# A change to a kernel

A Trainium2 kernel in Tile. Each change is traced through the code before it is run; then its result is given, and at the end why.

## The inputs

From the reference program:

~~~python
D_MODEL = 2048
BATCH = 1
SEQ = 256
DEPTH = 1
HEAD_DIM = 64
N_HEADS_SWA = 16
N_KV_SWA = 2
N_HEADS_FOX = 16
WINDOW = 128
BLOCK = 128
D_FF = 5632
CONV_WIDTH = 3
EPS = 1e-6
D_SWA = N_HEADS_SWA * HEAD_DIM
D_KV_SWA = N_KV_SWA * HEAD_DIM
D_FOX = N_HEADS_FOX * HEAD_DIM
D_MIX = D_SWA + D_FOX
D_IN = D_SWA + 2 * D_KV_SWA + 3 * D_FOX + N_HEADS_FOX
kernel_name = "hymba_swa_sink_fox_alibi_convffn"
_drawn_inputs = setup_inputs
def setup_inputs(seed: int = 0) -> dict:
    key = jax.random.key(seed)
    ks = jax.random.split(key, 17)
    f32 = jnp.float32
    nrm = lambda k, shape, s: jax.random.normal(k, shape, f32) * s
    gain = lambda k, n: 1.0 + 0.05 * jax.random.normal(k, (DEPTH, n), f32)
    return {
        "x": jax.random.normal(ks[0], (BATCH, SEQ, D_MODEL), f32),
        "pre_mix_g": gain(ks[1], D_MODEL),
        "w_in": nrm(ks[2], (DEPTH, D_MODEL, D_IN), D_MODEL ** -0.5),
        "b_forget": 2.0 + 0.5 * jax.random.normal(ks[3], (DEPTH, N_HEADS_FOX), f32),
        "sinks": nrm(ks[4], (DEPTH, N_HEADS_SWA), 1.0),
        "grp_swa_g": gain(ks[5], D_SWA),
        "grp_fox_g": gain(ks[6], D_FOX),
        "w_out": nrm(ks[7], (DEPTH, D_MIX, D_MODEL), D_MIX ** -0.5),
        "post_mix_g": gain(ks[8], D_MODEL),
        "pre_ffn_g": gain(ks[9], D_MODEL),
        "w_up": nrm(ks[10], (DEPTH, D_MODEL, 2 * D_FF), D_MODEL ** -0.5),
        "conv_w": nrm(ks[11], (DEPTH, CONV_WIDTH, 2 * D_FF), CONV_WIDTH ** -0.5),
        "conv_b": nrm(ks[12], (DEPTH, 2 * D_FF), 0.02),
        "w_down": nrm(ks[13], (DEPTH, D_FF, D_MODEL), D_FF ** -0.5),
        "post_ffn_g": gain(ks[14], D_MODEL),
    }
def setup_inputs(seed=0):
    import zlib
    import numpy as np
    out = dict(_drawn_inputs(seed))
    spreads = {}
    factors = {'conv_b': 3.541}
    for name, (base, spread) in spreads.items():
        noise = np.random.default_rng([zlib.crc32(name.encode()), seed]).standard_normal(out[name].shape)
        drawn = base * np.exp(spread * noise) if base else spread * noise
        out[name] = __import__('jax').numpy.asarray(drawn.astype(out[name].dtype))
    for name, factor in factors.items():
        out[name] = (out[name] * factor).astype(out[name].dtype)
    return out
~~~

## The kernel

This version passes the check below. Parts that the changes do not touch are left out, as marked.

~~~python
from contextlib import ExitStack
import concourse.bass as bass
import concourse.tile as tile
from concourse import mybir
from concourse._compat import with_exitstack
from concourse.masks import make_identity
F32 = mybir.dt.float32
F32R = mybir.dt.float32r
BF16 = mybir.dt.bfloat16
AF = mybir.ActivationFunctionType
ALU = mybir.AluOpType
AX = mybir.AxisListType
PSUM = bass.MemoryType.PSUM
DRAM = bass.MemoryType.DRAM
P = 128
S = 256
D = 2048
DFF = 5632
H = 16
KT = D // P
EPS = 1e-6
NEG = -1e30
FHALF = 22
HOLD = 3
FAST = (0, 2, 4, 6)
@with_exitstack
def hybrid_layer(ctx: ExitStack, tc: tile.TileContext, x, pre_mix_g, w_in, b_forget, sinks,
# ... lines 28 to 31 left out
    xf, of = x[0], out[0]
    w_in, w_out, w_up, w_down = w_in[0], w_out[0], w_up[0], w_down[0]
    conv_w = conv_w[0]
    const = ctx.enter_context(tc.tile_pool(name="const", bufs=1))
    main = ctx.enter_context(tc.tile_pool(name="main", bufs=1))
    wp = ctx.enter_context(tc.tile_pool(name="wp", bufs=4))
    small = ctx.enter_context(tc.tile_pool(name="small", bufs=4))
    ps = ctx.enter_context(tc.tile_pool(name="ps", bufs=1, space=PSUM))
    ctx.enter_context(tc.manual_schedule(engines={mybir.EngineType.PE}))
    def bank(tag="acc"):
        return ps.tile([P, 512], F32, tag=tag, bufs=4, name="bank_" + tag)
    now, todo = [0], {}
    def tick():
        now[0] += 1
        for f in todo.pop(now[0], []):
            f()
    def later(n, f):
        todo.setdefault(now[0] + n, []).append(f)
    UNIT = 1024
    WB = 5
    def w_load(src, a, c, pin=False):
        raw = wp.tile([P, UNIT], F32, tag="raw", bufs=5, name="raw")
        i = sp.dma_start(raw[:, :a * c].rearrange("p (a c) -> p a c", a=a), src)
        if pin:
            tc.keep_in_program_order(i)
        return raw, a, c
    LOW = 56
    def w_parts(n, keep=None, still=False):
        if keep and keep[0] is None:
            return keep[1]
        if keep:
            return [keep[0].tile([P, UNIT], F32R, tag="h" + x, bufs=keep[1], name="w" + x)[:, :n]
                    for x in ("hi", "lo")]
        hi = wp.tile([P, UNIT], F32R, tag="whi", bufs=WB, name="whi")
        lo = wp.tile([P, UNIT + 128], F32R, tag="wlo", bufs=WB, name="wlo")
        c = LOW if still else 0
        return [hi[:, :n], lo[:, c:c + n]]
    def w_high(unit, keep=None, still=False):
        raw, a, c = unit
        n = a * c
        hi, lo = w_parts(n, keep, still)
        act.copy(hi, raw[:, :n])
        def low():
            dve.tensor_tensor(lo, raw[:, :n], hi.bitcast(F32), op=ALU.subtract)
        return [x.rearrange("p (a c) -> p a c", a=a) for x in (hi, lo)], low
    def w_split(unit, pin=False, keep=None, begun=None, between=None, still=False):
        raw, a, c = unit
        n = a * c
# ... lines 80 to 92 left out
    def w_unit(src, a, c, keep=None):
        return w_split(w_load(src, a, c), keep=keep)
    def w_rows(w, k0, a, c0, c):
        return w[k0 * P:(k0 + a) * P, c0:c0 + c].rearrange("(a p) c -> p a c", p=P)
    ident = const.tile([P, P], F32, tag="ident", name="ident")
    make_identity(nc, ident)
    ones = const.tile([P, P], F32, tag="ones", name="ones")
    pool.memset(ones, 1.0)
    mhalf = const.tile([P, 1], F32, tag="mhalf", name="mhalf")
    pool.memset(mhalf, -0.5)
    const.tile([P, 120], F32, tag="room", name="room_c")
    small.tile([P, 112], F32, tag="room", bufs=1, name="room_s")
    gpre = const.tile([16, P], F32, tag="gpre", name="gpre")
    act.dma_start(gpre, pre_mix_g.rearrange("o (a p) -> (o a) p", p=P))
    x_in = main.tile([P, 2, D], F32, tag="x", name="x_in")
    xv = xf.rearrange("(t p) c -> p t c", p=P)
    first = [[], []]
    head = wp.tile([P, UNIT], F32, tag="raw", bufs=5, name="raw")
    for i in range(2):
        cs = slice(i * 256, (i + 1) * 256)
        tc.keep_in_program_order(sp.dma_start(x_in[:, :, cs], xv[:, :, cs]))
        tc.keep_in_program_order(
            sp.dma_start(head[:, i * 512:(i + 1) * 512].rearrange("p (a c) -> p a c", a=2),
                         w_rows(w_in, i * 2, 2, 1024, 256)))
    first[0].append((head, 4, 256))
    first[1].append(w_load(w_rows(w_in, 0, 4, 0, 256), 4, 256, True))
    def first_load(c):
        cs = slice(c * 512, (c + 1) * 512)
        tc.keep_in_program_order(sp.dma_start(x_in[:, :, cs], xv[:, :, cs]))
        for i, c0 in enumerate((1024, 0)):
            first[i].append(w_load(w_rows(w_in, c * 4, 4, c0, 256), 4, 256, True))
    first_load(1)
    junk = const.tile([P, 512], BF16, tag="junk", bufs=1, name="junk")
    dve.memset(junk, 0.0)
    warm = bank()
    def warm_up(n):
        for i in range(n):
            pe.matmul(warm, junk[:, 0:P], junk, start=True, stop=True)
    warm_up(6)
    gcol = const.tile([P, 48], F32, tag="gcol", name="gcol")
    gb = bank("att")
    pe.transpose(gb[:, :16], gpre, ident[:16, :16])
    act.copy(gcol[:, 0:16], gb[:, :16])
    def rstd_of(ssq, n, out_tag):
        v = small.tile([P, 1], F32, tag="rv", name="rv")
        dve.tensor_scalar(v, ssq, 1.0 / n, EPS, op0=ALU.mult, op1=ALU.add)
        r = small.tile([P, 1], F32, tag=out_tag, bufs=2, name=out_tag)
        pool.tensor_tensor(r, v, mhalf, op=ALU.pow)
        return r
    hT = main.tile([P, KT, 512], F32R, tag="hT", name="hT")
    def to_T(srcs, t0, n, g0, pin=False):
        for part in range(2):
            for kt, tb in srcs:
                hi = hT[:, kt, t0:t0 + n]
                gk = gcol[:, g0 + kt:g0 + kt + 1]
                if part == 0:
                    i = act.activation(hi, tb, AF.Copy, scale=gk)
                else:
                    i = dve.scalar_tensor_tensor(hT[:, kt, 256 + t0:256 + t0 + n], tb, gk,
                                                 hi.bitcast(F32), op0=ALU.mult, op1=ALU.subtract)
                if pin:
                    tc.keep_in_program_order(i)
    def diag_of(r):
        dg = small.tile([P, P], F32, tag="diag", bufs=2, name="diag")
        dve.tensor_scalar(dg, ident, r, None, op0=ALU.mult)
        return dg
    def row_of(dgs, bk):
        for t, dg in enumerate(dgs):
            pe.matmul(bk[:, t * P:(t + 1) * P], ones, dg, start=True, stop=True)
        return bk[:, 0:256]
    def unit_T(parts, u, banks, ticks=True, halves=False):
        hi, lo = parts
        def high(a):
            kt = u * 4 + a
            for m, b in enumerate(banks):
                pe.matmul(b, hi[:, a, m * P:(m + 1) * P], hT[:, kt, :], start=(kt == 0),
                          stop=(kt == KT - 1))
        def low(a):
            for m, b in enumerate(banks):
                pe.matmul(b[:, 256:512], lo[:, a, m * P:(m + 1) * P],
                          hT[:, u * 4 + a, 0:256], start=False, stop=False)
        high(0)
        high(1)
        if halves:
            low(0)
            low(1)
        high(2)
        if ticks:
            tick()
        for a in range(2 if halves else 0, 4):
            low(a)
        high(3)
        if ticks:
            tick()
    def proj_T(w, c0, banks):
        for v in (0, 2):
            parts = [w_split(w_load(w_rows(w, u * 4, 4, c0, 256), 4, 256), still=True)
                     for u in (v, v + 1)]
            steps = [(u, a) for u in range(2) for a in range(4)]
            def high(u, a):
                kt = (v + u) * 4 + a
                for m, b in enumerate(banks):
                    pe.matmul(b, parts[u][0][:, a, m * P:(m + 1) * P], hT[:, kt, :],
                              start=(kt == 0), stop=(kt == KT - 1))
            def low(u, a):
                for m, b in enumerate(banks):
                    pe.matmul(b[:, 256:512], parts[u][1][:, a, m * P:(m + 1) * P],
                              hT[:, (v + u) * 4 + a, 0:256], start=False, stop=False)
            for n, (u, a) in enumerate(steps[:-1]):
                high(u, a)
                if n in (2, 5):
                    tick()
            for n, (u, a) in enumerate(steps):
                low(u, a)
                if n == 4:
                    tick()
            high(*steps[-1])
            tick()
    def proj_T4(w, c0, banks):
        parts = {}
        def get(*us):
            for u in us:
                parts[u] = w_split(w_load(w_rows(w, u * 4, 4, c0, 256), 4, 256), still=True)
        def high(kt):
            u, a = divmod(kt, 4)
            for m, b in enumerate(banks):
                pe.matmul(b, parts[u][0][:, a, m * P:(m + 1) * P], hT[:, kt, :],
                          start=(kt == 0), stop=(kt == KT - 1))
        def low(kt):
            u, a = divmod(kt, 4)
            for m, b in enumerate(banks):
                pe.matmul(b[:, 256:512], parts[u][1][:, a, m * P:(m + 1) * P],
                          hT[:, kt, 0:256], start=False, stop=False)
        get(0, 1)
        for kt in range(8):
            high(kt)
        for kt in range(8):
            low(kt)
        tick()
        get(2, 3)
        for kt in range(8, 16):
            low(kt)
        for kt in range(8, 16):
            high(kt)
    def mm3(b, lhs, t, hi, lo, cols, first, last):
        h, l = lhs[:, t * P:(t + 1) * P], lhs[:, 256 + t * P:256 + (t + 1) * P]
        for i, (a, r) in enumerate(((h, hi), (h, lo), (l, hi))):
            pe.matmul(b, a, r[:, cols], start=(first and i == 0), stop=(last and i == 2))
    def split(hi, lo, src):
        act.copy(hi, src)
        dve.tensor_tensor(lo, src, hi.bitcast(F32), op=ALU.subtract)
    with tc.tile_pool(name="mixp", bufs=1) as mp:
        oT = [mp.tile([P, 512], F32R, tag="oT", bufs=16, name=f"oT{j}") for j in range(16)]
        sqs = mp.tile([P, 2, S], F32, tag="sqs", name="sqs")
        att = tc.tile_pool(name="att", bufs=1)
        ap = att.__enter__()
        rpre, dpre = [], []
        sqx = [small.tile([P, 4], F32, tag=f"sqx{t}", bufs=1, name=f"sqx{t}") for t in range(2)]
        def x_part(c, k2s, tag="att"):
            srcs = []
            for k2 in k2s:
                for j in range(2):
                    if tag == "acc" or j == 0:
                        tb = bank(tag)
                    kt = c * 4 + k2 * 2 + j
                    for t in range(2):
                        pe.transpose(tb[:, j * 256 + t * P:j * 256 + (t + 1) * P],
                                     x_in[:, t, kt * P:(kt + 1) * P], ident)
                    srcs.append((kt, tb[:, j * 256:(j + 1) * 256]))
            to_T(srcs, 0, 256, 0, True)
        squares = [(c, t) for c in range(4) for t in range(2)]
        def x_square(n):
            for _ in range(n):
                c, t = squares.pop(0)
                tc.keep_in_program_order(
                    act.activation(junk, x_in[:, t, c * 512:(c + 1) * 512], AF.Square,
                                   accum_out=sqx[t][:, c:c + 1]))
        scr = main.tile([P, 2 * D], F32, tag="y", name="scr")
        rowk, rowq, dist, u0, u1 = (scr[:, i * 256:(i + 1) * 256] for i in range(5))
        rot = [0]
        def scratch():
            rot[0] += 1
            i = 6 + rot[0] % 10
            return scr[:, i * 256:(i + 1) * 256]
        def rows_pre():
            rb = row_of(dpre, bank("att"))
            dve.tensor_copy(rowk, rb)
            act.activation(rowq, rb, AF.Copy, scale=0.125)
        begun = w_parts(UNIT, still=True)
        tc.keep_in_program_order(dve.tensor_copy(begun[0][:, 0:512], head[:, 0:512]))
        x_part(0, (0,), "acc")
        bkv = [bank("att"), bank("att")]
        bq0 = [bank(), bank()]
        for u in range(4):
            if u:
                parts = w_split(first[0][u], True, still=True)
            else:
                parts = w_split(first[0][u], True, begun=begun,
                                between=lambda: x_part(0, (1,), "acc"))
            if u < 2:
                first_load(u + 2)
            unit_T(parts, u, bkv, False, u == 0)
            if u:
                x_square((2, 3, 2)[u - 1])
            parts = w_split(first[1][u], True, still=True)
            if u == 0:
                x_square(1)
            if u < 3:
                x_part(u + 1, (0, 1))
            else:
                for t in range(2):
                    st = small.tile([P, 1], F32, tag="st", name="st")
                    dve.tensor_reduce(st, sqx[t], axis=AX.X, op=ALU.add)
                    rpre.append(rstd_of(st, D, f"rpre{t}"))
                    dpre.append(diag_of(rpre[t]))
                later(2, rows_pre)
            unit_T(parts, u, bq0)
        gst = const.tile([32, P], F32, tag="gst", name="gst")
        sp.dma_start(gst[0:16, :], pre_ffn_g.rearrange("o (a p) -> (o a) p", p=P))
        sp.dma_start(gst[16:24, :], grp_swa_g.rearrange("o (a p) -> (o a) p", p=P))
        sp.dma_start(gst[24:32, :], grp_fox_g.rearrange("o (a p) -> (o a) p", p=P))
        bfb = const.tile([P, H], F32, tag="bfb", name="bfb")
        sp.dma_start(bfb, b_forget[0].partition_broadcast(P))
        snk = const.tile([P, H], F32, tag="snk", name="snk")
        sp.dma_start(snk, sinks[0].partition_broadcast(P))
        nsnk = const.tile([P, H], F32, tag="nsnk", name="nsnk")
        pool.tensor_scalar(nsnk, snk, -1.0, None, op0=ALU.mult)
        def gains():
            gb2 = bank("att")
            pe.transpose(gb2[:, :32], gst, ident[:32, :32])
            dve.tensor_copy(gcol[:, 16:48], gb2[:, :32])
        later(5, gains)
        pool.iota(dist, pattern=[[-1, 256]], base=P, channel_multiplier=1,
                  allow_small_or_imprecise_dtypes=True)
        pool.affine_select(out=dist, in_=dist, compare_op=ALU.is_ge, fill=-NEG, base=P,
                           pattern=[[-1, 256]], channel_multiplier=1)
        pool.affine_select(out=dist, in_=dist, compare_op=ALU.is_ge, fill=-NEG, base=-1,
                           pattern=[[1, 256]], channel_multiplier=-1)
        for u, base in ((u0, 0), (u1, -P)):
            pool.memset(u, 1.0)
            pool.affine_select(out=u, in_=u, compare_op=ALU.is_ge, fill=0.0, base=base,
                               pattern=[[1, 256]], channel_multiplier=-1)
        vpa = ap.tile([P, 2, 2, P], F32R, tag="vpa", name="vpa")
        vpb = main.tile([P, 2, 2, 8, P], F32R, tag="x", name="vpb")
        NK = 3
        keys = ap.tile([P, 2 * NK, S], F32R, tag="keys", name="keys")
        khi, klo = ([keys[:, i + n, :] for i in range(NK)] for n in (0, NK))
        halves = slice(0, 64), slice(64, 128)
        c_dram = tc.dram_tile([H, S], F32, name="c_dram")
        def evac_sum(b, dst, row):
            c = scratch()
            act.copy(c, b[:, 256:512])
            dve.tensor_tensor(dst, b[:, 0:256], c, op=ALU.add)
            pool.tensor_tensor(dst, dst, row, op=ALU.mult)
        def q_pair(b):
            q = scratch()
            evac_sum(b, q, rowq)
            qh = ap.tile([P, 256], F32R, tag="qh", bufs=6, name="qh")
            ql = ap.tile([P, 256], F32R, tag="ql", bufs=6, name="ql")
            split(qh, ql, q)
            return qh, ql
        def k_pair(b, i):
            k = scratch()
            evac_sum(b, k, rowk)
            split(khi[i], klo[i], k)
        tiles = (1, slice(0, 256)), (0, slice(256, 384))
        def attend(j, q, ki, values, table, h0, sink, at, shared=False):
            qh, ql = q
            kh, kl = khi[ki], klo[ki]
            st = {}
            def scores():
                p = st["p"]
                sb = [bank("att") for _ in range(2)]
                passes = ((qh, kh), (ql, kh), (qh, kl))
                for cs, t, nk in ((slice(0, 256), 1, 256), (slice(256, 384), 0, P)):
                    for n, (a, b) in enumerate(passes):
                        for e, r in enumerate(halves):
                            pe.matmul(sb[e][:, cs], a[r, t * P:(t + 1) * P], b[r, 0:nk],
                                      start=(n == 0), stop=(n == 2))
                nm = small.tile([P, 2, 2], F32, tag="nm", name="nm")
                for t, cs in tiles:
                    for e in range(2):
                        dve.tensor_tensor_reduce(
                            p[:, e, cs], sb[e][:, cs], p[:, e, cs], -1.0,
                            nsnk[:, h0 + e:h0 + e + 1] if sink else -NEG,
                            ALU.add, ALU.min, nm[:, t, e:e + 1])
                rs = small.tile([P, 2, 2], F32, tag="rs", name="rs")
                if sink:
                    es = small.tile([P, 2, 2], F32, tag="es", name="es")
                    sk = snk[:, h0:h0 + 2].unsqueeze(1).to_broadcast([P, 2, 2])
                    dve.tensor_tensor(es, nm, sk, op=ALU.add)
                    act.activation(es, es, AF.Exp)
                for t, cs in tiles:
                    for e in range(2):
                        act.activation(p[:, e, cs], p[:, e, cs], AF.Exp, bias=nm[:, t, e:e + 1],
                                       scale=-1.0, accum_out=rs[:, t, e:e + 1])
                if sink:
                    dve.tensor_tensor(rs, rs, es, op=ALU.add)
                dve.reciprocal(rs, rs)
                for t, cs in tiles:
                    for e in range(2):
                        dve.tensor_scalar(p[:, e, cs], p[:, e, cs], rs[:, t, e:e + 1], None,
                                          op0=ALU.mult)
            def transposes():
                p = st["p"]
                st["h"] = ap.tile([P, 2, 384], F32R, tag="ph", name="ph")
                st["l"] = ap.tile([P, 2, 384], F32R, tag="pl", name="pl")
                for e in range(2):
                    pb = bank("att")
                    for i, c in enumerate((256, 0, P)):
                        pe.transpose(pb[:, i * P:(i + 1) * P], p[:, e, c:c + P], ident)
                    split(st["h"][:, e, :], st["l"][:, e, :], pb[:, :384])
            def weighted():
                ph, pl = st["h"], st["l"]
                o = bank("att")
                ov = o.rearrange("p (e q) -> p e q", e=2)
                first, second = slice(0, 256), slice(256, 384)
                if shared:
                    for n, p in enumerate((ph, pl)):
                        pe.matmul(ov, values(0), p[:, :, first], start=(n == 0), stop=False)
                    for n, p in enumerate((ph, pl)):
                        pe.matmul(ov[:, :, P:256], values(1), p[:, :, second], start=False,
                                  stop=(n == 1))
                    low = ap.tile([64, 2, 256], F32, tag="olow", name="olow")
                    act.copy(low, ov[64:128])
                    s = scratch()
                    for e, r in enumerate(halves):
                        dve.tensor_tensor(s[r, :], ov[0:64, e, :], low[:, e, :], op=ALU.add)
                    return [(slice(0, P), s)]
                passes = ((0, ph), (1, ph), (0, pl))
                for n, (hl, p) in enumerate(passes):
                    pe.matmul(ov, values(hl, 0), p[:, :, first], start=(n == 0), stop=False)
                for n, (hl, p) in enumerate(passes):
                    pe.matmul(ov[:, :, P:256], values(hl, 1), p[:, :, second], start=False,
                              stop=(n == 2))
                return [(r, ov[r, e, :]) for e, r in enumerate(halves)]
            def pv():
                sq = ap.tile([P, 256], F32, tag="sqo", bufs=1, name="sqo")
                for r, o in weighted():
                    g = gcol[r, 32 + j:33 + j]
                    hi, lo = oT[j][r, 0:256], oT[j][r, 256:512]
                    act.activation(hi, o, AF.Copy, scale=g)
                    act.activation(sq[r, :], o, AF.Square)
                    dve.scalar_tensor_tensor(lo, o, g, hi.bitcast(F32), op0=ALU.mult,
                                             op1=ALU.subtract)
                acc = sqs[:, j // 8, :]
                if j % 8 == 0:
                    pool.tensor_copy(acc, sq)
                else:
                    pool.tensor_tensor(acc, acc, sq, op=ALU.add)
            def tables():
                st["p"] = ap.tile([P, 2, 384], F32, tag="p", bufs=2, name="p")
                table(st["p"])
            for n, f in zip((max(at[0] - 3, 1),) + at, (tables, scores, transposes, pv)):
                later(n, f)
        def swa_pair(p, q, at):
            def table(t):
                for e in range(2):
                    slope = 2.0 ** (-8.0 * (2 * p + e + 1) / H)
                    pool.tensor_scalar(t[:, e, 0:256], dist, -slope, None, op0=ALU.mult)
                    pool.tensor_scalar(t[:, e, 256:384], dist[:, P:256], -slope, None,
                                       op0=ALU.mult)
            attend(p, q, p // 4, lambda t: vpa[:, t, p // 4, :], table, 2 * p, True, at,
                   True)
        cq = ap.tile([P, 2, H], F32, tag="cq", name="cq")
        def fox_pair(p, q, ki, at):
            def table(t):
                cb = ap.tile([P, 2, 256], F32, tag="cb", bufs=2, name="cb")
                sp.dma_start(cb.rearrange("p e k -> p (e k)"),
                             c_dram[2 * p:2 * p + 2, :].rearrange("e k -> (e k)")
                             .partition_broadcast(P))
                for e in range(2):
                    h = 2 * p + e
                    pool.tensor_scalar(t[:, e, 0:256], cb[:, e, :], -1.0, cq[:, 1, h:h + 1],
                                       op0=ALU.mult, op1=ALU.add)
                    pool.tensor_scalar(t[:, e, 256:384], cb[:, e, 0:P], -1.0, cq[:, 0, h:h + 1],
                                       op0=ALU.mult, op1=ALU.add)
                v = t[:, :, P:384]
                pool.affine_select(out=v, in_=v, compare_op=ALU.is_ge, fill=NEG, base=0,
                                   pattern=[[0, 4], [-1, P]], channel_multiplier=1)
            attend(8 + p, q, ki, lambda hl, t: vpb[:, hl, t, p, :], table, 2 * p, False, at)
        def stages(n, m):
            return n, n + 6 + 3 * m, n + 9 + 4 * m
        def kv_a():
            k32 = scratch()
            evac_sum(bkv[0], k32, rowk)
            ksw = scratch()
            sp.dma_start(ksw[64:128, :], k32[0:64, :])
            sp.dma_start(ksw[0:64, :], k32[64:128, :])
            for i, (e_src, o_src) in enumerate(((k32, ksw), (ksw, k32))):
                for r, src in zip(halves, (e_src, o_src)):
                    split(khi[i][r, :], klo[i][r, :], src[r, :])
            v32 = scratch()
            evac_sum(bkv[1], v32, rowk)
            def v_T():
                vb = bank("att")
                for t in range(2):
                    pe.transpose(vb[:, t * P:(t + 1) * P], v32[:, t * P:(t + 1) * P], ident)
                vv = vb[:, :256].rearrange("p (t k d) -> p t k d", t=2, k=2)
                split(vpa[:, :, :, 0:64], vpa[:, :, :, 64:128], vv)
            later(3, v_T)
        kv_a()
        for g in range(4):
            if g == 0:
                b2 = bq0
            else:
                b2 = [bank(), bank()]
                proj_T(w_in, g * 256, b2)
            for m in range(2):
                swa_pair(2 * g + m, q_pair(b2[m]), stages(7 + 8 * g, m))
        z = ap.tile([P, 2, H], F32, tag="z", name="z")
        for p0, npair, cols in ((0, 3, 384), (3, 3, 384), (6, 2, 272)):
            b2 = [bank(), bank()]
            c0 = 3328 + p0 * P
            per = 3 if cols == 272 else 2
            for k0 in range(0, KT, per):
                na = min(per, KT - k0)
                hi, lo = w_unit(w_rows(w_in, k0, na, c0, cols), na, cols)
                for a in range(na):
                    kt = k0 + a
                    for t, b in enumerate(b2):
                        mm3(b[:, :cols], hT[:, kt, :], t, hi[:, a, :], lo[:, a, :],
                            slice(0, cols), kt == 0, kt == KT - 1)
                    if kt % 4 != 0:
                        tick()
            for t, b in enumerate(b2):
                bv = b[:, :npair * P].rearrange("p (j c) -> p j c", c=P)
                vh, vl = vpb[:, 0, t, p0:p0 + npair, :], vpb[:, 1, t, p0:p0 + npair, :]
                act.activation(vh, bv, AF.Copy, scale=rpre[t])
                dve.scalar_tensor_tensor(vl, bv, rpre[t], vh.bitcast(F32), op0=ALU.mult,
                                         op1=ALU.subtract)
                if cols == 272:
                    dve.scalar_tensor_tensor(z[:, t, :], b[:, 256:272], rpre[t], bfb,
                                             op0=ALU.mult, op1=ALU.add)
        az = ap.tile([P, 2, H], F32, tag="az", name="az")
        act.activation(az, z, AF.Abs)
        act.activation(az, az, AF.Exp, scale=-1.0)
        act.activation(az, az, AF.Ln, bias=1.0)
        lf = ap.tile([P, 2, H], F32, tag="lf", name="lf")
        dve.scalar_tensor_tensor(lf, z, 0.0, az, op0=ALU.min, op1=ALU.subtract)
        def cumsum():
            cb0 = bank("att")
            pe.matmul(cb0[:H, 0:256], lf[:, 0, :], u0, start=True, stop=False)
            pe.matmul(cb0[:H, 0:256], lf[:, 1, :], u1, start=False, stop=True)
            cT = scr[0:H, 1280:1536]
            dve.tensor_copy(cT, cb0[:H, 0:256])
            sp.dma_start(c_dram, cT)
            cb1 = bank("att")
            pe.matmul(cb1[:, 0:H], u0[:, 0:P], lf[:, 0, :], start=True, stop=True)
            pe.matmul(cb1[:, H:2 * H], u0[:, P:256], lf[:, 0, :], start=True, stop=False)
            pe.matmul(cb1[:, H:2 * H], u1[:, P:256], lf[:, 1, :], start=False, stop=True)
            dve.tensor_copy(cq, cb1[:, 0:2 * H].rearrange("p (t h) -> p t h", t=2))
        later(7, cumsum)
        def group_rstd(i, into):
            gbk = bank("att")
            for t in range(2):
                pe.matmul(gbk[:, t:t + 1], sqs[:, i, t * P:(t + 1) * P], ones[:, 0:1],
                          start=True, stop=True)
            for t in range(2):
                into.append(rstd_of(gbk[:, t:t + 1], 1024, f"rg{i}{t}"))
        rstd_a, rstd_b = [], []
        later(30, lambda: group_rstd(0, rstd_a))
        for g in range(4):
            bq = [bank(), bank()]
            proj_T(w_in, 1280 + g * 256, bq)
            qs = [q_pair(b) for b in bq]
            bk = [bank(), bank()]
            proj_T(w_in, 2304 + g * 256, bk)
            for m in range(2):
                ki = (2 * g + m + 2) % NK
                k_pair(bk[m], ki)
                fox_pair(2 * g + m, qs[m], ki, stages(6, m))
        later(stages(6, 1)[2] + 4, lambda: group_rstd(1, rstd_b))
        mix_sb = main.tile([P, 2, D], F32, tag="y", name="mix_sb")
        mix = [[mix_sb[:, t, n * 512:(n + 1) * 512] for n in range(4)] for t in range(2)]
        def out_half(half, evac, chunks):
            for n in chunks:
                b2 = [bank(), bank()]
                for u in range(4):
                    hi, lo = w_unit(w_rows(w_out, half * 8 + u * 2, 2, n * 512, 512), 2, 512)
                    for a in range(2):
                        k = u * 2 + a
                        for t in range(2):
                            mm3(b2[t], oT[half * 8 + k], t, hi[:, a, :], lo[:, a, :],
                                slice(0, 512), k == 0, k == 7)
                        tick()
                for t, b in enumerate(b2):
                    evac(t, n, b)
        def evac_a(t, n, b):
            act.activation(mix[t][n], b, AF.Copy, scale=rstd_a[t])
        out_half(0, evac_a, range(4))
        att.__exit__(None, None, None)
        hold = tc.tile_pool(name="hold", bufs=1)
        hp = hold.__enter__()
        gbc = hp.tile([P, D], F32, tag="gbc", name="gbc_mix")
        sp.dma_start(gbc, post_mix_g[0].partition_broadcast(P))
        x_sb = main.tile([P, 2, D], F32, tag="x", name="x_sb")
        for t in range(2):
            sp.dma_start(x_sb[:, t, :], xf[t * P:(t + 1) * P, :])
        msq = [small.tile([P, 5], F32, tag=f"msq{t}", bufs=1, name=f"msq{t}") for t in range(2)]
        def evac_b(t, n, b, h=None):
            i, cs = (n, slice(0, 512)) if h is None else (4 if h else n,
                                                          slice(h * 256, h * 256 + 256))
            m = mix[t][n][:, cs]
            dve.scalar_tensor_tensor(m, b[:, cs], rstd_b[t], m, op0=ALU.mult, op1=ALU.add)
            act.activation(junk[:, cs], m, AF.Square, accum_out=msq[t][:, i:i + 1])
            pool.tensor_tensor(m, m, gbc[:, n * 512:(n + 1) * 512][:, cs], op=ALU.mult)
        out_half(1, evac_b, range(2))
        hT2 = main.tile([P, KT, 512], F32R, tag="hT", name="hT2")
# ... lines 602 to 604 left out
        sq2 = [small.tile([P, 4], F32, tag=f"sqm{t}", bufs=1, name=f"sqm{t}") for t in range(2)]
        def mix_rstd(t):
            st = small.tile([P, 1], F32, tag="st", name="st_m")
            dve.tensor_reduce(st, msq[t][:, 0:4 + t], axis=AX.X, op=ALU.add)
            rmix.append(rstd_of(st, D, f"rmix{t}"))
        def residual(t, n):
            xs = x_sb[:, t, n * 512:(n + 1) * 512]
            dve.scalar_tensor_tensor(xs, mix[t][n], rmix[t], xs, op0=ALU.mult, op1=ALU.add)
        def turn(t, n):
            tb = bank("att")
            for j in range(4):
                c = n * 512 + j * P
                pe.transpose(tb[:, j * P:(j + 1) * P], x_sb[:, t, c:c + P], ident)
            kts = [(n * 4 + j, tb[:, j * P:(j + 1) * P]) for j in range(4)]
            def high():
                for kt, b in kts:
                    act.activation(hT[:, kt, t * P:(t + 1) * P], b, AF.Copy,
                                   scale=gcol[:, 16 + kt:17 + kt])
            def low():
                for kt, b in kts:
                    dve.scalar_tensor_tensor(hT[:, kt, 256 + t * P:256 + (t + 1) * P], b,
                                             gcol[:, 16 + kt:17 + kt],
                                             hT[:, kt, t * P:(t + 1) * P].bitcast(F32),
                                             op0=ALU.mult, op1=ALU.subtract)
            return high, low
        def x_squares(t):
            for n in range(4):
                act.activation(junk, x_sb[:, t, n * 512:(n + 1) * 512], AF.Square,
                               accum_out=sq2[t][:, n:n + 1])
        def out_cols(n, t, cs):
            b = bank()
            for k, hi, lo in kept[n]:
                mm3(b[:, cs], oT[8 + k], t, hi, lo, cs, k == 0, k == 7)
            return b
        order = tc.manual_schedule(engines={mybir.EngineType.Activation, mybir.EngineType.DVE,
                                            mybir.EngineType.Pool})
        order.__enter__()
        whole = slice(0, 512)
        kept = {2: [], 3: []}
        pieces = []
        for n in (2, 3):
            for u in range(4):
                raw = w_load(w_rows(w_out, 8 + u * 2, 2, n * 512, 512), 2, 512)
                (hi, lo), low = w_high(raw, (hp, 4) if n == 2 else None)
                low()
                kept[n] += [(u * 2 + a, hi[:, a, :], lo[:, a, :]) for a in range(2)]
                if n == 3 and u == 3:
# ... lines 652 to 655 left out
        def gate_unit(u):
            (hi, lo), low = w_high(w_load(w_rows(w_up, u * 4, 4, 0, 256), 4, 256),
                                       still=True)
            gate.extend((hi[:, i, :], lo[:, i, :]) for i in range(4))
            return low
        gate_unit(0)()
        evac_b(0, 3, out_cols(3, 0, whole))
# ... lines 663 to 671 left out
        lows[0]()
        for _, low in turns:
            low()
        evac_b(1, 2, out_cols(2, 1, slice(0, 256)), 0)
        lows[1]()
        turns = [turn(0, 2), turn(0, 3)]
        for high, _ in turns:
            high()
        turns[0][1]()
        evac_b(1, 2, out_cols(2, 1, slice(256, 512)), 1)
        turns[1][1]()
        mix_rstd(1)
# ... lines 684 to 686 left out
    with tc.tile_pool(name="ffn", bufs=1) as fp:
        cst = fp.tile([88, 4, P], F32, tag="cst", name="cst")
# ... lines 689 to 691 left out
        cw = fp.tile([P, 4, 88], F32, tag="cw", name="cw")
        rowf = fp.tile([P, 256], F32, tag="rowf", name="rowf")
        def ffn_tables():
            for t in range(2):
                st2 = small.tile([P, 1], F32, tag="st", name="st_x")
                dve.tensor_reduce(st2, sq2[t], axis=AX.X, op=ALU.add)
                dffn.append(diag_of(rstd_of(st2, D, f"rffn{t}")))
            def rows():
                cbk = bank("att")
                for k in range(4):
                    pe.transpose(cbk[:, k * 88:(k + 1) * 88], cst[:, k, :], ident[:88, :88])
                dve.tensor_copy(cw.rearrange("p k c -> p (k c)"), cbk[:, :352])
                dve.tensor_copy(rowf, row_of(dffn, bank("att")))
            return rows
        NU = 4
        ubuf, rings, cnt = [], {}, [0]
        ROOM = 4128
        def conv_room():
            room = fp.tile([P, ROOM], F32, tag="room", name="room")
            ubuf[:] = [room[:, i * 258:(i + 1) * 258] for i in range(NU)]
            for u in ubuf:
                pool.memset(u[:, 0:2], 0.0)
            at = NU * 258
            for tag, n in (("cs", 3), ("yg", 4), ("yv", 4)):
                rings[tag] = [room[:, at + i * 256:at + (i + 1) * 256] for i in range(n)]
                at += n * 256
        def from_ring(tag):
            r = rings[tag]
            r.append(r.pop(0))
            return r[-1]
        conv_room()
        y_sb = main.tile([P, 2, D], F32, tag="y", name="y_sb")
        def conv(b, ch, dst_tag):
            u = ubuf[cnt[0] % NU]
            cnt[0] += 1
            c = from_ring("cs")
            act.copy(c, b[:, 256:512])
            dve.tensor_tensor(u[:, 2:258], b[:, 0:256], c, op=ALU.add)
            pool.tensor_tensor(u[:, 2:258], u[:, 2:258], rowf, op=ALU.mult)
# ... lines 731 to 738 left out
        def first_gate():
            banks = [bank(), bank()]
            def one(t, u):
                ts = slice(t * P, t * P + P)
                both = u >= 2
                ls = slice(0, 256) if both else ts
                def v(x):
                    return x.rearrange("p (h t c) -> p h t c", h=2, t=2)[:, :, t, :]
                for low in (False, True)[:1 if both and t == 0 else 2]:
                    for kt in range(u * 4, u * 4 + 4):
                        hi, lo = gate[kt]
                        for m, b in enumerate(banks):
                            ms = slice(m * P, (m + 1) * P)
                            if low:
# ... lines 753 to 775 left out
        def token_sums(into, y0, y1):
            s = fp.tile([P, 4, P], F32, tag="cst", name="s")
            a11, a21 = y0[:, 0:P], y0[:, P:256]
            a12, a22 = y1[:, 0:P], y1[:, P:256]
            dve.tensor_tensor(s[:, 0, :], a21, a22, op=ALU.add)
            dve.tensor_tensor(s[:, 2, :], a11, a21, op=ALU.subtract)
            dve.tensor_tensor(s[:, 1, :], s[:, 0, :], a11, op=ALU.subtract)
            dve.tensor_tensor(s[:, 3, :], a12, s[:, 1, :], op=ALU.subtract)
            split(into[:, 0:512], into[:, 512:UNIT], s.rearrange("p k c -> p (k c)"))
        def product(b, lh, ll, rhs, cols, first, last, to=None):
            hi, lo = rhs
            for i, (a, r) in enumerate(((lh, hi), (lh, lo), (ll, hi))):
                pe.matmul(b[:, to] if to else b, a, r[:, cols], start=(first and i == 0),
                          stop=(last and i == 2))
        def fast_pass(G, sums, order, k00, c0, load, tb, early, late, add_early, hold=1,
# ... lines 791 to 793 left out
            def of(k, t):
                return G[k][:, t * P:(t + 1) * P], G[k][:, 256 + t * P:256 + (t + 1) * P]
            def parts(src, n, into=None):
                hi, lo = into or w_parts(n)
                split(hi, lo, src)
                return hi, lo
# ... lines 800 to 802 left out
            started, held = set(), []
            def first(bk):
                new = id(bk) not in started
                started.add(id(bk))
                return new
# ... lines 808 to 813 left out
                    def s_of(j):
                        return (sums[:, i, j * P:(j + 1) * P],
                                sums[:, i, 512 + j * P:512 + (j + 1) * P])
# ... lines 817 to 849 left out
            def block(i, bk=None, cols=None):
                b, t, c = blocks[i]
                for n, (k, w) in enumerate(held):
                    product(bk or b, *of(k, t), w, cols or c, bk is not None and n == 0,
                            n == len(held) - 1, cols and slice(cols.start - 512, cols.stop - 512))
            return block
        ysq = [small.tile([P, 5], F32, tag=f"ysq{t}", bufs=1, name=f"ysq{t}") for t in range(2)]
        for half in range(2):
            G = [fp.tile([P, 512], F32R, tag="G", bufs=FHALF, name=f"G{j}") for j in range(FHALF)]
# ... lines 859 to 861 left out
            for g in range(FHALF // 2):
# ... lines 863 to 886 left out
                if g in FAST:
                    if sums is None:
                        sums = main.tile([P, len(FAST), UNIT], F32R, tag="x", name="sums")
                    token_sums(sums[:, FAST.index(g), :], *ys)
            def down(t, n, b, h=None):
                i, cs = (n, slice(0, 512)) if h is None else (n + h, slice(h * 256, h * 256 + 256))
                ys = y_sb[:, t, n * 512:(n + 1) * 512][:, cs]
                dve.tensor_tensor(ys, b[:, cs], ys, op=ALU.add)
                act.activation(junk[:, cs], ys, AF.Square, accum_out=ysq[t][:, i:i + 1])
            extra = fp.tile([P, 2, UNIT], F32, tag="gbc", name="extra")
            tb = fp.tile([P, 3, UNIT], F32, tag="room", name="tb")
            spare = [extra[:, 0, :], extra[:, 1, :], tb[:, 2, :]]
            loads = [0]
            def load(src):
                i = loads[0] % 8
                loads[0] += 1
                if i < 5:
                    return w_load(src, 1, UNIT)[0]
                sp.dma_start(spare[i - 5].rearrange("p (a c) -> p a c", a=1), src)
                return spare[i - 5]
            for n in (0, 2):
# ... lines 908 to 911 left out
                def y_of(t, c):
                    return y_sb[:, t, (n + c) * 512:(n + c + 1) * 512]
                def add_early():
# ... lines 915 to 922 left out
                    s = fp.tile([P, 512], F32, tag="cst", name="s")
# ... lines 924 to 934 left out
                if final:
                    rest = main.tile([P, 2, 2, UNIT], F32R, tag="hT", name="rest")
# ... lines 937 to 950 left out
        def gain(t, n, h=None, into=None):
            cs = slice(0, 512) if h is None else slice(h * 256, h * 256 + 256)
            ys = y_sb[:, t, n * 512:(n + 1) * 512][:, cs]
            pool.tensor_tensor(ys if into is None else into, ys,
                               gbf[:, n * 512:(n + 1) * 512][:, cs], op=ALU.mult)
        def before_last(t, n):
            st = small.tile([P, 1], F32, tag="st", name="st_y")
            dve.tensor_reduce(st, ysq[t][:, 0:n], axis=AX.X, op=ALU.add)
            v = small.tile([P, 1], F32, tag="rv", name="rv")
            dve.tensor_scalar(v, st, 1.0 / D, EPS, op0=ALU.mult, op1=ALU.add)
            return v
        def rstd_y(t, n, v):
            v2 = small.tile([P, 1], F32, tag="rv", name="rv")
            dve.scalar_tensor_tensor(v2, ysq[t][:, n:n + 1], 1.0 / D, v, op0=ALU.mult, op1=ALU.add)
            r = small.tile([P, 1], F32, tag="ry", bufs=2, name="ry")
            pool.tensor_tensor(r, v2, mhalf, op=ALU.pow)
            return r
        def finish(t, cs, r, q, y=None):
            dve.scalar_tensor_tensor(y_sb[:, t, cs], y_sb[:, t, cs] if y is None else y, r,
                                     x_back[:, t, cs], op0=ALU.mult, op1=ALU.add)
            q.dma_start(of[t * P:(t + 1) * P, cs], y_sb[:, t, cs])
# ... lines 972 to 974 left out
        x_back = main.tile([P, 2, D], F32, tag="x", name="x_back")
        for t in range(2):
            sp.dma_start(x_back[:, t, :], x_dram[t * P:(t + 1) * P, :])
        gbf = fp.tile([P, D], F32, tag="gbc", name="gbc_ffn")
# ... lines 979 to 998 left out
        last = fp.tile([P, 256], F32, tag="last", name="last")
# ... lines 1000 to 1012 left out
_INS = ['x', 'pre_mix_g', 'w_in', 'b_forget', 'sinks', 'grp_swa_g', 'grp_fox_g', 'w_out',
        'post_mix_g', 'pre_ffn_g', 'w_up', 'conv_w', 'conv_b', 'w_down', 'post_ffn_g']
_OUTS = [((1, 256, 2048), 'float32')]
def kernel(**inputs):
# ... lines 1017 to 1023 left out
    for name in _INS:
        a = _np.ascontiguousarray(inputs[name])
        arrays[f"in_{name}_dram"] = a
        args.append(nc.dram_tensor(f"in_{name}_dram", a.shape, _mybir.dt.from_np(a.dtype), kind="ExternalInput").ap())
    for i, (shape, dtype) in enumerate(_OUTS):
        dt = _mybir.dt.from_np(_np.dtype(dtype))
        args.append(nc.dram_tensor(f"out_{i}_dram", shape, dt, kind="ExternalOutput").ap())
# ... lines 1031 to 1036 left out
~~~

## The check

Each version is built for the chip and then run in the instruction-level simulator with its race detector on. The run must end, and the outputs must be finite and agree with the reference within bounds. A version can fail by a data race, a semaphore race, a deadlock, NaN or inf, wrong values, a read of memory that it has not written, or a refusal by the build. The simulator fills memory that was never written with NaN and refuses most reads of bytes that still belong to an earlier tile. Tile gives a tile its slot at its first write; tiles of one tag take their slots in the order in which the code first writes them, while other ready work may be reordered; a deadlock over slots is found when the kernel is built. The race detector takes semaphore waits and drains, with what follows from them, as order. Queue order serves between TensorE's matmuls and transposes, except in the row-tile case below; on another engine it does not order a compute instruction's write after an earlier compute instruction's read, whatever the distance. It also counts as data races, when nothing orders them, two engines on one PSUM bank and 32-partition quadrant, reads included; two matmuls from different row tiles of one tiling mode into one bank and quadrant; and two Pool instructions in which different Q7 cores both read or both write the same 16 partitions, the cores being counted from each operand's start partition. A wait on an engine's compute instruction covers its earlier compute instructions. Most reads of SBUF or PSUM bytes last written under another tensor's name are refused, padding included.

## Change 1, to the kernel above

~~~diff
--- before.py
+++ after.py
@@ -333,7 +333,7 @@
             pool.affine_select(out=u, in_=u, compare_op=ALU.is_ge, fill=0.0, base=base,
                                pattern=[[1, 256]], channel_multiplier=-1)
         vpa = ap.tile([P, 2, 2, P], F32R, tag="vpa", name="vpa")
-        vpb = main.tile([P, 2, 2, 8, P], F32R, tag="x", name="vpb")
+        vpb = main.tile([P, 2, 8, 2, 2, 64], F32R, tag="x", name="vpb")
         NK = 3
         keys = ap.tile([P, 2 * NK, S], F32R, tag="keys", name="keys")
         khi, klo = ([keys[:, i + n, :] for i in range(NK)] for n in (0, NK))
@@ -395,8 +395,9 @@
                                           op0=ALU.mult)
             def transposes():
                 p = st["p"]
-                st["h"] = ap.tile([P, 2, 384], F32R, tag="ph", name="ph")
-                st["l"] = ap.tile([P, 2, 384], F32R, tag="pl", name="pl")
+                both = ap.tile([P, 2, 2, 384], F32R, tag="phl", name="phl")
+                st["h"], st["l"] = both[:, :, 0, :], both[:, :, 1, :]
+                st["both"] = both
                 for e in range(2):
                     pb = bank("att")
                     for i, c in enumerate((256, 0, P)):
@@ -419,22 +420,35 @@
                     for e, r in enumerate(halves):
                         dve.tensor_tensor(s[r, :], ov[0:64, e, :], low[:, e, :], op=ALU.add)
                     return [(slice(0, P), s)]
-                passes = ((0, ph), (1, ph), (0, pl))
-                for n, (hl, p) in enumerate(passes):
-                    pe.matmul(ov, values(hl, 0), p[:, :, first], start=(n == 0), stop=False)
-                for n, (hl, p) in enumerate(passes):
-                    pe.matmul(ov[:, :, P:256], values(hl, 1), p[:, :, second], start=False,
-                              stop=(n == 2))
-                return [(r, ov[r, e, :]) for e, r in enumerate(halves)]
+                s = ap.tile([P, 256], F32, tag="sqo", bufs=1, name="osum")
+                low = ap.tile([64, 2, 256], F32, tag="olow", name="olow")
+                for e, r in enumerate(halves):
+                    if e:
+                        o = bank("att")
+                        ov = o.rearrange("p (e q) -> p e q", e=2)
+                    p = st["both"][:, e]
+                    pe.matmul(ov, values(e, 0), p[:, :, first], start=True, stop=False)
+                    pe.matmul(ov[:, :, P:256], values(e, 1), p[:, :, second], start=False,
+                              stop=True)
+                    act.copy(low[:, e, :], ov[64:128, 0, :])
+                    dve.tensor_tensor(low[:, e, :], ov[0:64, 0, :], low[:, e, :], op=ALU.add)
+                    dve.tensor_tensor(s[r, :], ov[0:64, 1, :], low[:, e, :], op=ALU.add)
+                return [(slice(0, P), s)]
             def pv():
-                sq = ap.tile([P, 256], F32, tag="sqo", bufs=1, name="sqo")
+                if shared:
+                    sq = ap.tile([P, 256], F32, tag="sqo", bufs=1, name="sqo")
                 for r, o in weighted():
+                    if not shared:
+                        sq = o
                     g = gcol[r, 32 + j:33 + j]
                     hi, lo = oT[j][r, 0:256], oT[j][r, 256:512]
                     act.activation(hi, o, AF.Copy, scale=g)
-                    act.activation(sq[r, :], o, AF.Square)
+                    if shared:
+                        act.activation(sq[r, :], o, AF.Square)
                     dve.scalar_tensor_tensor(lo, o, g, hi.bitcast(F32), op0=ALU.mult,
                                              op1=ALU.subtract)
+                    if not shared:
+                        act.activation(sq, o, AF.Square)
                 acc = sqs[:, j // 8, :]
                 if j % 8 == 0:
                     pool.tensor_copy(acc, sq)
@@ -470,7 +484,7 @@
                 v = t[:, :, P:384]
                 pool.affine_select(out=v, in_=v, compare_op=ALU.is_ge, fill=NEG, base=0,
                                    pattern=[[0, 4], [-1, P]], channel_multiplier=1)
-            attend(8 + p, q, ki, lambda hl, t: vpb[:, hl, t, p, :], table, 2 * p, False, at)
+            attend(8 + p, q, ki, lambda e, t: vpb[:, t, p, e], table, 2 * p, False, at)
         def stages(n, m):
             return n, n + 6 + 3 * m, n + 9 + 4 * m
         def kv_a():
@@ -516,8 +530,9 @@
                     if kt % 4 != 0:
                         tick()
             for t, b in enumerate(b2):
-                bv = b[:, :npair * P].rearrange("p (j c) -> p j c", c=P)
-                vh, vl = vpb[:, 0, t, p0:p0 + npair, :], vpb[:, 1, t, p0:p0 + npair, :]
+                bv = b[:, :npair * P].rearrange("p (j e c) -> p (j e) c", e=2, c=64)
+                vh, vl = (vpb[:, t, p0:p0 + npair, :, i, :].rearrange("p j e c -> p (j e) c")
+                          for i in range(2))
                 act.activation(vh, bv, AF.Copy, scale=rpre[t])
                 dve.scalar_tensor_tensor(vl, bv, rpre[t], vh.bitcast(F32), op0=ALU.mult,
                                          op1=ALU.subtract)
~~~

### Trace

1. The diff, hunk by hunk.
 - `vpb` (pool main, tag "x") becomes `[P, 2, 8, 2, 2, 64]`, indexed as t, pair, head e, hi/lo, column.
 - `transposes` replaces tags "ph" and "pl" with one "phl" tile, `[P, 2, 2, 384]`, and takes `st["h"]`, `st["l"]` and `st["both"]` from it.
 - `weighted`, fox branch: three passes on one bank become two "att" banks, one per head, with `low` (tag "olow") and `s` (tag "sqo", name "osum").
 - `pv`: fox uses `s` as both `o` and `sq`, squares it in place, and issues that square last.
 - `fox_pair`: the values lambda becomes `vpb[:, t, p, e]`.
 - V evacuation: `bv`, `vh` and `vl` are re-viewed per head.

2. Size of `vpb`. Old: 2·2·8·128 = 4096 elements per partition. New: 2·8·2·2·64 = 4096. The slot in tag "x" is unchanged (`x_in` is 2·2048 = 4096). "phl" holds 2·2·384·4 = 6144 bytes, against 3072 + 3072 before. "olow" and "sqo" already exist in the same pool with these shapes. Space does not grow.

3. V evacuation: does every column reach its head? For p0=0, npair=3, `bv` is `b[:, :384]` viewed as `[P, 6, 64]`; block 2j+e is pair j, head e. `vpb[:, t, 0:3, :, i, :]` has strides 256 (pair), 128 (e), 1 (c). Merging j and e needs the j step to equal 2·128 = 256, which it does, giving `[P, 6, 64]` at step 128. Block 5 lands on pair 2, head 1. The middle trip p0=3 fills pairs 3..5. The last, p0=6, npair=2, takes 256 columns as four blocks; columns 256:272 still go to `z`. All eight pairs, both t and both i are written before the fox pairs. `vh.bitcast(F32)` keeps the element size; a strided bitcast view also occurs where `vpa[:, :, :, 0:64]` is split. `scalar_tensor_tensor` has one PSUM tensor (`bv`) and one SBUF tensor (`vh`), within the Trainium skill's limit of one PSUM tensor input for VectorE. This closes.

4. "phl" contents. For e=0, `split(st["h"][:, 0, :], st["l"][:, 0, :], pb[:, :384])` writes `both[:, 0, 0, :]` and `both[:, 0, 1, :]`; e=1 writes the other two quarters. All 1536 elements are written under one name. In the SWA path `p[:, :, first]` is `[P, 2, 256]` with an e step of 768, the same values as before. The `pb` order (256, 0, 128) makes columns 0:256 key tile 0 for queries 0..255 and columns 256:384 key tile 1 for queries 128..255.

5. Does one "phl" slot make a cycle with PE's manual order? In fox, now=T: pair m=0 has scores T+6, transposes T+12, pv T+15; m=1 has T+6, T+15, T+19. At T+15 m=0's `pv` was registered before m=1's `transposes`, so the readers of the first tile come first in PE order. The next group starts after two `proj_T` of 8 ticks each; its transposes are at T+28, after T+19. SWA: m=0 transposes at n+6 and pv at n+9; m=1 transposes at n+9, again registered later, and pv at n+13. Group g's n is 7+8g on a clock already 8g further, so the next transposes are at n+16+6. Each release is issued before the next first write.

6. The fox arithmetic. `values(e, t)` is `[P, 2, 64]`, contiguous, 128 stationary columns: hi then lo. `st["both"][:, e]` is `[P, 2, 384]`: hi then lo probabilities. The first matmul streams 2·256 = 512 columns into `ov` `[P, 2, 256]`, one whole bank. Thus `ov[0:64, 0]` = vh·ph, `ov[64:128, 0]` = vl·ph, `ov[0:64, 1]` = vh·pl, and `ov[64:128, 1]` = vl·pl is unused. The old three passes are exactly the three used terms. The second matmul adds key tile 1 at queries 128..255 for both probability parts: 2·128 columns matching `p[:, :, second]`. `start=True` covered all 512 columns and four quadrants, so the Trainium skill's bit rule makes the second matmul add.

7. Is a three-dimensional stationary operand legal? Its free pattern is [64,2],[1,64], one contiguous run of 128 elements, with partitions in dim 0 alone. Moving and output are also three-dimensional, as before. The Trainium skill sets 128 stationary columns and no dimension count for the ordinary mode; no printed line shows a builder limit. A residual doubt stays here.

8. Summation for e=0: `act.copy(low[:, 0, :], ov[64:128, 0, :])` moves partitions 64..127 to 0..63. DVE then adds `ov[0:64, 0, :]` to `low` in place, and `ov[0:64, 1, :]` plus `low` goes to `s[0:64]`. For e=1 a fresh bank is used, `low[:, 1, :]` is written, and the output is `s[64:128]`. Every DVE add has one PSUM and one SBUF input, both starting at partition 0. Each `low` half is written before it is read. ACT and DVE reads of one bank are ordered through `low`, and Tile's bank dependencies also cover them and the PE writes. No bank collision.

9. Do the extra "att" banks jam? Four slots exist. `pv` takes two per fox pair, each freed by the ACT copy and two DVE adds. Those need only their matmuls, the "olow" slot (freed by the previous pair's DVE adds) and the "sqo" slot (freed by Pool's previous sum). None needs a later PE instruction. With `pv` and `transposes` on one tick four banks are asked for in sequence, each able to free. No cycle.

10. In-place square. Could `act.activation(sq, o, AF.Square)` destroy `o` early? Its readers are ACT's Copy to `hi` and DVE's `lo`. Tile records write-after-read on both; DVE's `lo` waits for `hi`, and the square waits for `lo`, so that wait chain also places the square after Copy's read. Input and output addresses coincide exactly, so each element is read before its own write.

11. Accumulation: after the loop `sq` is `s`, both 64-row halves written under "osum". For j=8 Pool copies it to `sqs[:, 1, :]`; for j=15 it adds. The next `osum` waits for that read in the one-slot tag. SWA keeps its separate `sq`, written over all 128 rows through r = slice(0, P). With the fox r now slice(0, P), `gcol[r, 32 + j:33 + j]` is `[128, 1]` and `oT[j]` gets 128 rows of `hi` and `lo`: heads 0 and 1 stacked as before.

12. Weighing: layout, terms, slots and orders all close. The riskiest new access is the in-place square over `o`, closed by Tile's dependency on the preceding `scalar_tensor_tensor(lo, o, g, hi...)`; the stationary's extra dimension is a smaller build doubt. The forecast is that the version passes.

Verdict before the run: it passes the check (chance of passing: 87 in 100).

### Result

The version passed the check. It also gave the right result on a Trainium2 chip.

## Why change 1 passed

A near version deadlocked:

~~~text
DeadlockException: Deadlock detected!
Tile x_sb_3481 (needed by I-3482, InstDMACopy from kernel.py::600) is waiting for a slot of tag 'x' of pool 'main' (bufs=1); all of that tag's slots are held by vpb_439.
Tile mix_sb_3001 (needed by I-3172, InstActivation from kernel.py::591) is waiting for a slot of tag 'y' of pool 'main' (bufs=1); all of that tag's slots are held by scr_137.
Tile bank_acc_3294 (needed by I-3302, InstMatmult from kernel.py::240) is waiting for a slot of tag 'acc' of pool 'ps' (bufs=4); all of that tag's slots are held by bank_acc_3002, bank_acc_3003, bank_acc_3174, bank_acc_3175.
[cut]
~~~

From that version to this one:

~~~diff
--- before.py
+++ after.py
@@ -421,5 +421,5 @@
                         dve.tensor_tensor(s[r, :], ov[0:64, e, :], low[:, e, :], op=ALU.add)
                     return [(slice(0, P), s)]
-                s = scratch()
+                s = ap.tile([P, 256], F32, tag="sqo", bufs=1, name="osum")
                 low = ap.tile([64, 2, 256], F32, tag="olow", name="olow")
                 for e, r in enumerate(halves):
@@ -436,12 +436,18 @@
                 return [(slice(0, P), s)]
             def pv():
-                sq = ap.tile([P, 256], F32, tag="sqo", bufs=1, name="sqo")
+                if shared:
+                    sq = ap.tile([P, 256], F32, tag="sqo", bufs=1, name="sqo")
                 for r, o in weighted():
+                    if not shared:
+                        sq = o
                     g = gcol[r, 32 + j:33 + j]
                     hi, lo = oT[j][r, 0:256], oT[j][r, 256:512]
                     act.activation(hi, o, AF.Copy, scale=g)
-                    act.activation(sq[r, :], o, AF.Square)
+                    if shared:
+                        act.activation(sq[r, :], o, AF.Square)
                     dve.scalar_tensor_tensor(lo, o, g, hi.bitcast(F32), op0=ALU.mult,
                                              op1=ALU.subtract)
+                    if not shared:
+                        act.activation(sq, o, AF.Square)
                 acc = sqs[:, j // 8, :]
                 if j % 8 == 0:
~~~

The easiest place to break was the storage of the fox sum. `s = ap.tile([P, 256], F32, tag="sqo", bufs=1, name="osum")` keeps it out of `scr`, whose tag "y" slot `mix_sb` takes next.

The near version had `s = scratch()`. The last fox pair has `stages(6, 1)`, so its `pv` runs at tick 19. `out_half(0, ...)` ticks 8 times per chunk, which puts that `pv` in the third chunk, but `evac_a` first writes `mix_sb` after the first chunk. That write waits for `scr`, which waits for the late `pv`. PE is in manual order, and the third chunk's matmul, ahead of that `pv`, needs an "acc" bank. The message shows all four held, two for each of the first two chunks, and `mix_sb_3001` waiting on `scr_137`. The rules are one slot per tag in pool `main` (code) and PE in written order (code). `x_sb` waiting on `vpb` likely follows, since late `pv` calls still read `vpb`.

With "osum", the last use of `scr` is in the final `q_pair` and `k_pair` work, before `out_half`. "sqo" has one slot, so a separate `sq` would need it while "osum" is still read; `sq = o`, squared after `lo` is formed, avoids that (not run separately).

The trace in hindsight. The forecast was right. Step 9 came nearest: it puts the sum in the one-slot "sqo" and finds "No cycle", which the build confirms. Yet it never compares `scr` with `mix_sb`, so the slot risk that the near version met stays unexamined; the closing weight went to the in-place square, closed soundly in step 10. Recounted: T+12, T+15, T+19 and T+28 in step 5, 6144 bytes in step 4's tile as summed in step 2, 4096 elements of `vpb`, strides 256 and 128 in step 3, and the three terms of step 6 all hold. The result settles step 7's doubt over the stationary operand, built and right on the chip.

To carry over. When deferred work gets a new temporary, compare its last use with the first write of the next tile in that slot, and check whether PE's fixed order puts the deferred work behind matmuls that need banks freed by that write.
